# A change to a kernel

A Trainium2 kernel in Tile. Each change is traced through the code before it is run; then its result is given, and at the end why.

## The inputs

From the reference program:

~~~python
D_MODEL = 1024
BATCH = 1
SEQ = 2048
DEPTH = 1
CTX_LEN = 256
GRID_W = 64
N_HEADS = 8
HEAD_DIM = 64
D_ATT = N_HEADS * HEAD_DIM
WIN_ROWS_MAX = 8
WIN_COLS = 16
D_CONV = 512
CONV_WIDTH = 31
N_GROUPS = 4
EXPERTS_PER_GROUP = 8
N_EXPERTS = N_GROUPS * EXPERTS_PER_GROUP
TOP_K_IN_GROUP = 2
D_EXPERT = 512
MOE_BLOCK = 128
NORM_EPS = 1e-6
NEG_INF = -1e30
Q0 = 0
K0 = Q0 + D_ATT
V0 = K0 + D_ATT
GLU0 = V0 + D_ATT
GA0 = GLU0 + 2 * D_CONV
GB0 = GA0 + D_MODEL
D_IN = GB0 + D_MODEL
kernel_name = "hybrid_natten_conformer_hmoe_dit"
_drawn_inputs = setup_inputs
def setup_inputs(seed: int = 0) -> dict:
    key = jax.random.key(seed)
    ks = jax.random.split(key, 25)
    L, D = DEPTH, D_MODEL
    def nrm(k, shape, s):
        return jax.random.normal(k, shape, jnp.float32) * s
    return {
        "x": nrm(ks[0], (BATCH, SEQ, D), 1.0),
        "c": nrm(ks[1], (BATCH, D), 1.0),
        "ctx": nrm(ks[2], (BATCH, CTX_LEN, D), 1.0),
        "c_ctx": nrm(ks[3], (D,), 1.0),
        "w_mod": nrm(ks[4], (L, D, 6 * D), 0.5 * D ** -0.5),
        "b_mod": nrm(ks[5], (L, 6 * D), 0.01),
        "norm_mix": 1.0 + nrm(ks[6], (L, D), 0.02),
        "w_in": nrm(ks[7], (L, D, D_IN), D ** -0.5),
        "rpb": nrm(ks[8], (L, N_HEADS, 2 * WIN_ROWS_MAX - 1, 2 * WIN_COLS - 1), 0.1),
        "w_att_out": nrm(ks[9], (L, D_ATT, D), D_ATT ** -0.5),
        "conv_w": nrm(ks[10], (L, CONV_WIDTH, D_CONV), CONV_WIDTH ** -0.5),
        "conv_b": nrm(ks[11], (L, D_CONV), 0.01),
        "conv_ln_g": 1.0 + nrm(ks[12], (L, D_CONV), 0.02),
        "conv_ln_b": nrm(ks[13], (L, D_CONV), 0.01),
        "w_conv_out": nrm(ks[14], (L, D_CONV, D), D_CONV ** -0.5),
        "w_o": nrm(ks[15], (L, D, D), D ** -0.5),
        "norm_ffn": 1.0 + nrm(ks[16], (L, D), 0.02),
        "w_router_group": nrm(ks[17], (L, D, N_GROUPS), D ** -0.5),
        "b_router_group": nrm(ks[18], (L, N_GROUPS), 0.01),
        "w_router_expert": nrm(ks[19], (L, D, N_EXPERTS), D ** -0.5),
        "b_router_expert": nrm(ks[20], (L, N_EXPERTS), 0.01),
        "w_exp_gate": nrm(ks[21], (L, N_EXPERTS, D, D_EXPERT), D ** -0.5),
        "w_exp_up": nrm(ks[22], (L, N_EXPERTS, D, D_EXPERT), D ** -0.5),
        "w_exp_down": nrm(ks[23], (L, N_EXPERTS, D_EXPERT, D), D_EXPERT ** -0.5),
        "final_norm": 1.0 + nrm(ks[24], (D,), 0.02),
    }
def setup_inputs(seed=0):
    import zlib
    import numpy as np
    out = dict(_drawn_inputs(seed))
    spreads = {}
    factors = {'ctx': 3.399,
     'b_mod': 5.087,
     'norm_mix': 8.0,
     'rpb': 8.0,
     'conv_b': 8.0,
     'conv_ln_g': 8.0,
     'conv_ln_b': 8.0,
     'norm_ffn': 4.938,
     'b_router_group': 8.0,
     'b_router_expert': 8.0,
     'final_norm': 2.852}
    for name, (base, spread) in spreads.items():
        noise = np.random.default_rng([zlib.crc32(name.encode()), seed]).standard_normal(out[name].shape)
        drawn = base * np.exp(spread * noise) if base else spread * noise
        out[name] = __import__('jax').numpy.asarray(drawn.astype(out[name].dtype))
    for name, factor in factors.items():
        out[name] = (out[name] * factor).astype(out[name].dtype)
    return out
~~~

## The kernel

This version passes the check below. Parts that the changes do not touch are left out, as marked.

~~~python
from contextlib import ExitStack
import concourse.bass as bass
import concourse.tile as tile
from concourse import mybir
F32 = mybir.dt.float32
F32R = mybir.dt.float32r
BF16 = mybir.dt.bfloat16
I32 = mybir.dt.int32
AF = mybir.ActivationFunctionType
OP = mybir.AluOpType
AX = mybir.AxisListType
PSUM = bass.MemoryType.PSUM
DRAM = bass.MemoryType.DRAM
S, D, CTX = 2048, 1024, 256
H, HD = 8, 64
NE, DE = 32, 512
NCH, CW = 4, 512
CT, NT = 256, 2
GB, DB, WS = 10, 4, 11
POOL_LO = (("g", 1), ("d", 2))
SK = S + CTX
TAPS = 31
EPS = 1e-6
BIG = 1e30
def _f(ap):
    return ap.bitcast(F32)
class Net:
    def __init__(self, ctx, tc, I, out, scratch):
        self.ctx, self.tc, self.nc = ctx, tc, tc.nc
        self.I, self.out, self.scratch = I, out, scratch
        nc = tc.nc
        self.V, self.A, self.P, self.T, self.SY = nc.vector, nc.scalar, nc.gpsimd, nc.tensor, nc.sync
    def split(self, hi, lo, src):
        self.A.activation(out=hi, in_=src, func=AF.Copy)
        self.V.tensor_tensor(out=lo, in0=src, in1=_f(hi), op=OP.subtract)
    def rstd(self, pool, ss, n, scale):
        V = self.V
        a = pool.tile([128, n], F32, name="rs_a")
        V.tensor_scalar(out=a, in0=ss, scalar1=scale, scalar2=EPS, op0=OP.mult, op1=OP.add)
        r = pool.tile([128, n], F32, name="rs_r")
        self.A.activation(out=r, in_=a, func=AF.Sqrt)
        y = pool.tile([128, n], F32, name="rs_y")
        V.reciprocal(out=y, in_=r)
        V.tensor_tensor(out=r, in0=y, in1=y, op=OP.mult)
        V.tensor_tensor(out=r, in0=r, in1=a, op=OP.mult)
        V.tensor_scalar(out=r, in0=r, scalar1=-0.5, scalar2=1.5, op0=OP.mult, op1=OP.add)
        V.tensor_tensor(out=y, in0=y, in1=r, op=OP.mult)
        return y
    def constants(self):
        ctx, tc, V, P, SY, I = self.ctx, self.tc, self.V, self.P, self.SY, self.I
        cp = self.cp = ctx.enter_context(tc.tile_pool(name="const", bufs=1))
        diff = cp.tile([128, 128], F32, name="diff")
        P.iota(diff, pattern=[[1, 128]], base=0, channel_multiplier=-1, allow_small_or_imprecise_dtypes=True)
        self.ident = cp.tile([128, 128], F32, name="ident")
        V.tensor_scalar(out=self.ident, in0=diff, scalar1=0.0, scalar2=None, op0=OP.is_equal)
        self.tri = cp.tile([128, 128], BF16, name="tri")
        V.tensor_scalar(out=self.tri, in0=diff, scalar1=0.0, scalar2=None, op0=OP.is_gt)
        self.ones = cp.tile([128, 128], BF16, name="ones")
        V.memset(self.ones, 1.0)
        self.mod = cp.tile([128, 48], F32, name="mod")
        self.modc = cp.tile([128, 16], F32, name="modc")
        self.small = {}
        for n, w in (("norm_mix", 8), ("norm_ffn", 8), ("conv_b", 4), ("conv_ln_g", 4), ("conv_ln_b", 4),
                     ("b_mod", 48)):
            t = cp.tile([128, w], F32, name=n)
            self.nc.scalar.dma_start(out=t, in_=I[n])
            self.small[n] = t
        t = cp.tile([128, 4, TAPS], F32, name="conv_w")
        self.nc.scalar.dma_start(out=t, in_=I["conv_w"])
        self.small["conv_w"] = t
    def mod_tiles(self, pool, jkp, js, scb, with_ctx):
        V, A, P, SY, I = self.V, self.A, self.P, self.SY, self.I
        for j in js:
            w = pool.tile([128, D], F32, name="wmod", bufs=4)
            SY.dma_start(out=w, in_=I["w_mod_t"][j])
            scr = jkp.tile([128, D], F32, name="junk")
            V.scalar_tensor_tensor(out=scr, in0=w, scalar=1.0, in1=scb[:, 0, :], op0=OP.mult, op1=OP.mult,
                                   accum_out=self.mod[:, j:j + 1])
            if with_ctx:
                pr = pool.tile([128, D], F32, name="mprod", bufs=2)
                P.tensor_tensor(out=pr, in0=w, in1=scb[:, 1, :], op=OP.mult)
                A.activation(out=pr, in_=pr, func=AF.Copy, accum_out=self.modc[:, j:j + 1])
    def stage_a(self, wcp):
        ctx, tc, nc = self.ctx, self.tc, self.nc
        V, A, P, T, SY, I = self.V, self.A, self.P, self.T, self.SY, self.I
        sc = self.scratch
        self.q_s = sc("q_s", [2, 4, 128, S], F32)
        self.k_s = sc("k_s", [2, 4, 128, SK], F32)
        self.v_s = sc("v_s", [H, 128, SK // 128, 128], F32)
        self.ga_s = sc("ga_s", [8, 128, S], F32)
        self.gb_s = sc("gb_s", [8, 128, S], F32)
        self.y_s = sc("y_s", [4, 128, S], F32)
        st, s3 = ExitStack(), ExitStack()
        tpp = st.enter_context(tc.tile_pool(name="tp", bufs=2, space=PSUM))
        pjp = st.enter_context(tc.tile_pool(name="pj", bufs=4, space=PSUM))
        jkp = s3.enter_context(tc.tile_pool(name="jk", bufs=1, space=PSUM))
        xp = s3.enter_context(tc.tile_pool(name="x", bufs=2, side="right"))
        mod, modc, small, ident = self.mod, self.modc, self.small, self.ident
        with tc.tile_pool(name="mod", bufs=1) as mp:
            scb = mp.tile([128, 2, D], F32, name="scb")
            SY.dma_start(out=scb, in_=bass.AP(tensor=I["cc"].tensor, offset=I["cc"].offset,
                                              ap=[[0, 128], [D, 2], [1, D]]))
            A.activation(out=scb, in_=scb, func=AF.Silu)
            self.mod_tiles(mp, jkp, list(range(8, 16)) + list(range(8)), scb, True)
        hp = st.enter_context(tc.tile_pool(name="h", bufs=1))
        hTh, hTl = [], []
        for c in range(NCH):
            hTh.append(hp.tile([128, 8, CW], F32R, name=f"hTh{c}"))
            hTl.append(hp.tile([128, 8, CW], F32R, name=f"hTl{c}"))
        wp = st.enter_context(tc.tile_pool(name="w", bufs=2))
        s2 = ExitStack()
        op = s2.enter_context(tc.tile_pool(name="o", bufs=2))
        cxp = s3.enter_context(tc.tile_pool(name="hc", bufs=1, side="right"))
        hTh.append(cxp.tile([128, 8, CTX], F32R, name="hTh4"))
        hTl.append(cxp.tile([128, 8, CTX], F32R, name="hTl4"))
        AB = {}
        def ab(key, m):
            bm = small["b_mod"]
            a = self.cp.tile([128, 8], F32, name="a1" + key)
            b = self.cp.tile([128, 8], F32, name="b1" + key)
            V.tensor_tensor(out=a, in0=m[:, 8:16], in1=bm[:, 8:16], op=OP.add)
            V.scalar_tensor_tensor(out=a, in0=a, scalar=1.0, in1=small["norm_mix"], op0=OP.add, op1=OP.mult)
            V.tensor_tensor(out=b, in0=m[:, 0:8], in1=bm[:, 0:8], op=OP.add)
            AB[key] = a, b
        def load_chunk(c):
            src, nt, key = (I["x"], 4, "x") if c < NCH else (I["ctx"], 2, "c")
            base = c * 4 if c < NCH else 0
            ss = xp.tile([128, 4], F32, name="ss")
            xs = []
            for t in range(nt):
                x = xp.tile([128, D], F32, name="xt", bufs=4)
                nc.scalar.dma_start(out=x, in_=src[(base + t) * 128:(base + t + 1) * 128, :])
                j = jkp.tile([128, D], F32, name="junk")
                A.activation(out=j, in_=x, func=AF.Square, accum_out=ss[:, t:t + 1])
                xs.append(x)
            return xs, ss, nt, key
        def norm_chunk(c, loaded):
            xs, ss, nt, key = loaded
            a1, b1 = AB[key]
            r = self.rstd(xp, ss[:, :nt], nt, 1.0 / D)
            for t in range(nt):
                V.tensor_scalar(out=xs[t], in0=xs[t], scalar1=r[:, t:t + 1], scalar2=None, op0=OP.mult)
            w = nt * 128
            for k in range(8):
                p = tpp.tile([128, CW], F32, name="tp")
                for t in range(nt):
                    T.transpose(p[:, t * 128:(t + 1) * 128], xs[t][:, k * 128:(k + 1) * 128], ident)
                f = xp.tile([128, CW], F32, name="hf")
                A.activation(out=f[:, :w], in_=p[:, :w], func=AF.Identity, scale=a1[:, k:k + 1], bias=b1[:, k:k + 1])
                V.tensor_copy(out=hTh[c][:, k, :], in_=f[:, :w])
                V.tensor_tensor(out=hTl[c][:, k, :], in0=f[:, :w], in1=_f(hTh[c][:, k, :]), op=OP.subtract)
        def load_w(m):
            f = wp.tile([128, 8, 128], F32, name="wf", bufs=1)
            SY.dma_start(out=f, in_=I["w_in"][m])
            h = wp.tile([128, 8, 128], F32R, name="wh")
            l = wp.tile([128, 8, 128], F32R, name="wl")
            A.activation(out=h, in_=f, func=AF.Copy)
            P.tensor_tensor(out=l, in0=f, in1=_f(h), op=OP.subtract)
            return h, l
        def project(w, c):
            n = CW if c < NCH else CTX
            p = pjp.tile([128, CW], F32, name="pj")
# ... lines 163 to 167 left out
        def do_qk(dst, i, w, c, scale):
            p, n = project(w, c)
            h = op.tile([128, CW], F32R, name="oh")
            l = op.tile([128, CW], F32R, name="ol")
            if scale == 1.0:
                self.split(h[:, :n], l[:, :n], p)
            else:
                A.activation(out=h[:, :n], in_=p, func=AF.Copy, scale=scale)
                V.scalar_tensor_tensor(out=l[:, :n], in0=p, scalar=scale, in1=_f(h[:, :n]), op0=OP.mult, op1=OP.subtract)
            SY.dma_start(out=dst[0, i, :, c * CW:c * CW + n], in_=_f(h[:, :n]))
            SY.dma_start(out=dst[1, i, :, c * CW:c * CW + n], in_=_f(l[:, :n]))
        def do_v(i, w, c):
            p, n = project(w, c)
            nt = n // 128
            f = xp.tile([128, CW], F32, name="hf")
            A.activation(out=f[:, :n], in_=p, func=AF.Copy)
            q = tpp.tile([128, CW], F32, name="tp")
            for t in range(nt):
                T.transpose(q[:, t * 128:(t + 1) * 128], f[:, t * 128:(t + 1) * 128], ident)
            o = xp.tile([128, 4, 2, 128], F32R, name="vs")
# ... lines 188 to 191 left out
        filler = []
        def pop(n):
            for _ in range(n):
                if filler:
                    filler.pop(0)()
        def conv_block(i, u):
            acc = up.tile([128, S], F32, name="cacc")
            cw = small["conv_w"]
            def tap(t):
                if t == 0:
                    V.tensor_scalar(out=acc, in0=u[:, 0:S], scalar1=cw[:, i, 0:1], scalar2=small["conv_b"][:, i:i + 1],
                                    op0=OP.mult, op1=OP.add)
                else:
                    V.scalar_tensor_tensor(out=acc, in0=u[:, t:t + S], scalar=cw[:, i, t:t + 1], in1=acc,
                                           op0=OP.mult, op1=OP.add)
                if t == TAPS - 1:
                    SY.dma_start(out=self.y_s[i], in_=acc)
            for t in range(TAPS):
                filler.append(lambda t=t: tap(t))
        def do_glu(i, u, wa, wg, c):
            pa, n = project(wa, c)
            pg, _ = project(wg, c)
            g = sgp.tile([128, CW], F32, name="sg")
            A.activation(out=g, in_=pg, func=AF.Sigmoid)
            V.tensor_tensor(out=u[:, 15 + c * CW:15 + (c + 1) * CW], in0=pa, in1=g, op=OP.mult)
        def do_gate(dst, i, w, c):
            p, n = project(w, c)
            g = sgp.tile([128, CW], F32, name="sg")
            A.activation(out=g, in_=p, func=AF.Sigmoid)
            SY.dma_start(out=dst[i, :, c * CW:(c + 1) * CW], in_=g)
        lc = {0: load_chunk(0)}
        wk = [load_w(4), load_w(5)]
        ab("x", mod)
        for c in range(NCH + 1):
            if c < NCH:
                lc[c + 1] = load_chunk(c + 1)
            if c == NCH:
                ab("c", modc)
            norm_chunk(c, lc.pop(c))
            for i in range(2):
                do_qk(self.k_s, i, wk[i], c, 1.0)
        for i in range(2, 4):
            w = load_w(4 + i)
            for c in range(NCH + 1):
                do_qk(self.k_s, i, w, c, 1.0)
        for i in range(4):
            w = load_w(8 + i)
            for c in range(NCH + 1):
                do_v(i, w, c)
# ... lines 241 to 246 stand in the diff
            V.memset(u[:, 0:15], 0.0)
            V.memset(u[:, S + 15:S + 30], 0.0)
            wa, wg = load_w(12 + i), load_w(16 + i)
            for c in range(NCH):
                do_glu(i, u, wa, wg, c)
                pop(4)
            conv_block(i, u)
            w = load_w(i)
            for c in range(NCH):
                do_qk(self.q_s, i, w, c, -0.125)
                pop(2)
        for i in range(8):
            w = load_w(28 + i)
            for c in range(NCH):
                do_gate(self.gb_s, i, w, c)
                pop(4)
        pop(len(filler))
        s4.close()
        s2.close()
        s2, s4 = ExitStack(), ExitStack()
        sgp = s2.enter_context(tc.tile_pool(name="sg", bufs=2))
        self.bias_source(s4.enter_context(tc.tile_pool(name="bs", bufs=1, side="right")))
        norm = self.conv_norm(s4.enter_context(tc.tile_pool(name="cn", bufs=2, side="right")), tpp)
        jkp = s4.enter_context(tc.tile_pool(name="jk2", bufs=1, space=PSUM))
        dots = self.mod_rest(s4.enter_context(tc.tile_pool(name="mr", bufs=1, side="right")), jkp)
        while norm or dots:
            filler += norm[:2] + dots[:1]
            norm, dots = norm[2:], dots[1:]
        for i in range(8):
            w = load_w(20 + i)
            if i == 6:
                pop(len(filler))
                s4.close()
                self.conv_weights(wcp())
            for c in range(NCH):
                do_gate(self.ga_s, i, w, c)
                pop(4)
        s2.close()
        st.close()
    def conv_norm(self, p, tp):
        V, A, T, SY = self.V, self.A, self.T, self.SY
        ident, small = self.ident, self.small
        z_s = self.z_s = self.scratch("z_s", [4, 128, S], F32)
        steps = []
        def chunk(c):
            cs = slice(c * CW, (c + 1) * CW)
            X = {}
            def load():
                X["y"] = p.tile([128, 4, CW], F32, name="yt", bufs=1)
                SY.dma_start(out=X["y"], in_=self.y_s[:, :, cs].rearrange("i p n -> p i n"))
                X["mv"] = p.tile([128, 4, 2], F32, name="mv", bufs=1)
                X["x"] = p.tile([128, 4, CW], F32, name="cx", bufs=1)
            def stats(t):
                q = tp.tile([128, CW], F32, name="tp")
                for i in range(4):
                    T.transpose(q[:, i * 128:(i + 1) * 128], X["y"][:, i, t * 128:(t + 1) * 128], ident)
# ... lines 303 to 306 left out
            def norm():
                mv = X["mv"]
                r = self.rstd(p, mv[:, :, 1], 4, 1.0)
                for t in range(4):
                    x = X["x"][:, t, :]
                    V.tensor_scalar(out=x, in0=x, scalar1=mv[:, t, 0:1], scalar2=r[:, t:t + 1], op0=OP.subtract,
                                    op1=OP.mult)
            def swish(i):
                q = tp.tile([128, CW], F32, name="tp")
                for t in range(4):
                    T.transpose(q[:, t * 128:(t + 1) * 128], X["x"][:, t, i * 128:(i + 1) * 128], ident)
                z = p.tile([128, CW], F32, name="z", bufs=2)
                A.activation(out=z, in_=q, func=AF.Silu, scale=small["conv_ln_g"][:, i:i + 1],
# ... lines 320 to 323 left out
            steps.append(norm)
# ... lines 325 to 328 left out
    def conv_weights(self, p):
        A, P, SY, I = self.A, self.P, self.SY, self.I
        self.w_conv = []
        raw = self.conv_raw = lambda: p.tile([128, 4, CT], F32, name="raw", bufs=2)
        for k in range(4):
            f = raw()
            SY.dma_start(out=f, in_=I["w_conv"][:, k, :].rearrange("p (a b) -> p a b", a=4))
# ... lines 336 to 338 left out
            A.activation(out=h, in_=f, func=AF.Copy)
# ... lines 340 to 344 left out
        self.SY.dma_start(out=f, in_=self.z_s[:, :, c * CT:(c + 1) * CT].rearrange("i p n -> p i n"))
        return f
    def stage_conv(self, between):
        tc = self.tc
        V, A, P, T, SY = self.V, self.A, self.P, self.T, self.SY
        self.ycg_s = self.scratch("ycg_s", [8, 128, S], F32)
        NC = S // CT
        with ExitStack() as st:
            p = st.enter_context(tc.tile_pool(name="cv", bufs=2, side="right"))
            pp = st.enter_context(tc.tile_pool(name="cpp", bufs=4, space=PSUM))
# ... lines 355 to 359 left out
            def parts(f, lo=P):
                zh = p.tile([128, 4, CT], F32R, name="zh")
                zl = p.tile([128, 4, CT], F32R, name="zl")
                A.activation(out=zh, in_=f, func=AF.Copy)
                lo.tensor_tensor(out=zl, in0=f, in1=_f(zh), op=OP.subtract)
                return zh, zl
            st.enter_context(tc.manual_schedule())
# ... lines 367 to 370 left out
            for c in range(NC):
                zh, zl = Z.pop(c)
                for m in range(8):
                    x = c * 8 + m
                    q = pp.tile([128, CW], F32, name="co")[:, 0:CT]
# ... lines 376 to 380 left out
                    g = G.pop(x)
                    V.tensor_tensor(out=g, in0=q, in1=g, op=OP.mult)
# ... lines 383 to 391 left out
    def bias_source(self, p):
        V, SY, I = self.V, self.SY, self.I
        pd = self.scratch("pd", [H, 15, 128], F32)
        r = p.tile([120, 31], F32, name="rp")
        SY.dma_start(out=r, in_=I["rpb"])
        t = p.tile([120, 128], F32, name="rpad")
        V.memset(t, 0.0)
        V.tensor_scalar(out=t[:, 48:79], in0=r, scalar1=-1.0, scalar2=None, op0=OP.mult)
        SY.dma_start(out=pd.rearrange("h r c -> (h r) c"), in_=t)
        n = 15 * 128
        self.sk = self.scratch("sk", [H, 64 * (n + 1)], F32)
        self.nc.scalar.dma_start(
            out=bass.AP(tensor=self.sk.tensor, offset=self.sk.offset, ap=[[64 * (n + 1), H], [n + 1, 64], [1, n]]),
            in_=bass.AP(tensor=pd.tensor, offset=pd.offset, ap=[[n, H], [0, 64], [1, n]]))
    def attention_start(self, hp, kp):
        V, P, SY = self.V, self.P, self.SY
        ck = kp.tile([128, 64], F32, name="ck")
        P.iota(ck, pattern=[[1, 64]], base=0, channel_multiplier=0, allow_small_or_imprecise_dtypes=True)
# ... lines 410 to 413 left out
        V.tensor_scalar(out=cs, in0=cs, scalar1=0.0, scalar2=48.0, op0=OP.max, op1=OP.min)
        cm = kp.tile([128, 64], F32, name="cm")
        c2 = kp.tile([128, 64], F32, name="c2")
        V.tensor_scalar(out=ck, in0=ck, scalar1=cs, scalar2=None, op0=OP.subtract)
        V.tensor_scalar(out=c2, in0=ck, scalar1=0.0, scalar2=None, op0=OP.is_ge)
        V.scalar_tensor_tensor(out=c2, in0=ck, scalar=15.5, in1=c2, op0=OP.is_lt, op1=OP.mult)
        V.tensor_scalar(out=cm, in0=c2, scalar1=-BIG, scalar2=BIG, op0=OP.mult, op1=OP.add)
# ... lines 421 to 460 left out
        self.at = HS, load_head, Ps, PTs
# ... lines 462 to 465 left out
    def stage_attention(self, ap):
        tc = self.tc
        V, A, P, T, SY, I = self.V, self.A, self.P, self.T, self.SY, self.I
        ident = self.ident
# ... lines 470 to 472 left out
        with ExitStack() as st:
            wp = st.enter_context(tc.tile_pool(name="aw", bufs=2))
            sp = st.enter_context(tc.tile_pool(name="as", bufs=2, space=PSUM))
            tp = st.enter_context(tc.tile_pool(name="at", bufs=2, space=PSUM))
            op = st.enter_context(tc.tile_pool(name="ao", bufs=2, space=PSUM))
            den = {}
            def qk(n):
# ... lines 480 to 499 left out
                for x, (a, b, y) in enumerate(parts):
                    V.tensor_tensor_reduce(out=sb[:, a:b], in0=sf[:, a:b], in1=y.rearrange("p a b -> p (a b)"), scale=1.0,
                                           scalar=mc[:, x - 1:x] if x else BIG, op0=OP.add, op1=OP.min,
                                           accum_out=mc[:, x:x + 1])
                return h, j, w, sb, mc[:, x:x + 1]
            def probs(n, x):
                h, j, w, sb, mc = x
                p = Ps[n % NP].rearrange("p a b -> p (a b)")
                A.activation(out=p[:, 0:w], in_=sb[:, 0:w], func=AF.Exp, scale=-1.0, bias=mc,
                             accum_out=den[h][:, j:j + 1])
            def trans(n):
# ... lines 511 to 519 left out
                for blocks, i in (([2, 3, 4, 5], b0), (second, i0)):
                    m = len(blocks)
                    t = tp.tile([128, 4, 128], F32, name="t")
                    for x, b in enumerate(blocks):
                        T.transpose(t[:, x, :], p[:, b, :], ident)
                    self.split(th[:, i:i + m, cols], tl[:, i:i + m, cols], t[:, :m, :])
            def pv(g):
# ... lines 527 to 547 left out
                def out():
                    r = (h % 2) * 64
                    w = wp.tile([64, 256], F32, name="ot")
                    A.activation(out=w, in_=O[0][64:128], func=AF.Copy)
# ... lines 552 to 554 left out
            def normalise(b, c):
# ... lines 556 to 562 left out
                def scale():
                    t = tp.tile([128, 4, 128], F32, name="t")
                    for x in range(4):
                        T.transpose(t[:, x, :], rx[:, x].rearrange("p a b -> p (a b)"), ident)
                    z = att[:, b, c * CW:(c + 1) * CW]
                    V.tensor_tensor(out=z, in0=z, in1=t.rearrange("p a b -> p (a b)"), op=OP.mult)
                return [spread, lambda: None, scale]
            def load_out(k):
                h = ap.tile([128, D], F32R, name=f"wah{k}")
                l = ap.tile([128, D], F32R, name=f"wal{k}")
                for half in range(2):
                    c = slice(half * CW, (half + 1) * CW)
                    f = wp.tile([128, 4, 2, 64], F32, name="rx").rearrange("p a b c -> p (a b c)")
                    SY.dma_start(out=f, in_=I["w_att"][:, k, c])
                    P.tensor_copy(out=h[:, c], in_=f)
                    P.tensor_tensor(out=l[:, c], in0=f, in1=_f(h[:, c]), op=OP.subtract)
                self.w_att.append((h, l))
            self.w_att = []
            steps = []
            N = H * 16
            st.enter_context(tc.manual_schedule())
            cur = None
            for n in range(-2, N + 2):
# ... lines 586 to 597 left out
                    cur[1]()
                    cur[2]()
                    h, gg = divmod((n - 3) // 2, 8)
                    if h % 2 and gg % 2:
                        steps += normalise(h // 2, gg // 2)
                if steps:
                    steps.pop(0)()
                if n in (8, 11, 14, 25):
                    load_out(len(self.w_att))
            for f in steps:
                f()
    def mod_rest(self, p, jkp):
        V, A, SY, I = self.V, self.A, self.SY, self.I
        mod, small = self.mod, self.small
        self.rows = self.scratch("rows", [4, D], F32)
        scb = p.tile([128, D], F32, name="scb2", bufs=1)
        SY.dma_start(out=scb, in_=I["cc"][0:1, :].to_broadcast([128, D]))
        A.activation(out=scb, in_=scb, func=AF.Silu)
        def dot(j):
            w = p.tile([128, D], F32, name="wmod2", bufs=3)
            SY.dma_start(out=w, in_=I["w_mod_t"][j])
            scr = jkp.tile([128, D], F32, name="junk")
            V.scalar_tensor_tensor(out=scr, in0=w, scalar=1.0, in1=scb, op0=OP.mult, op1=OP.mult,
                                   accum_out=mod[:, j:j + 1])
        def finish():
            V.tensor_tensor(out=mod[:, 16:48], in0=mod[:, 16:48], in1=small["b_mod"][:, 16:48], op=OP.add)
            v4 = p.tile([128, 4, 8], F32, name="v4", bufs=1)
            V.tensor_copy(out=v4[:, 0], in_=mod[:, 16:24])
            V.scalar_tensor_tensor(out=v4[:, 1], in0=mod[:, 32:40], scalar=1.0, in1=small["norm_ffn"], op0=OP.add,
                                   op1=OP.mult)
            V.tensor_copy(out=v4[:, 2], in_=mod[:, 24:32])
            V.tensor_copy(out=v4[:, 3], in_=mod[:, 40:48])
            SY.dma_start(out=self.rows.rearrange("r (k p) -> p r k", p=128), in_=v4)
        return [lambda j=j: dot(j) for j in range(16, 48)] + [finish]
    def stage_out(self):
        ctx, tc, nc = self.ctx, self.tc, self.nc
        V, A, P, T, SY, I = self.V, self.A, self.P, self.T, self.SY, self.I
        sc, ident, att = self.scratch, self.ident, self.att
# ... lines 636 to 641 left out
        with ExitStack() as st:
            wp = st.enter_context(tc.tile_pool(name="ow", bufs=1))
            p = st.enter_context(tc.tile_pool(name="ot", bufs=2))
            rp = st.enter_context(tc.tile_pool(name="rt", bufs=2))
            tp = st.enter_context(tc.tile_pool(name="otp", bufs=2, space=PSUM))
            pp = st.enter_context(tc.tile_pool(name="opp", bufs=4, space=PSUM))
            lp = st.enter_context(tc.tile_pool(name="olp", bufs=1, space=PSUM))
            wa, wo = self.w_att, []
            def load_o(k):
# ... lines 651 to 653 left out
                SY.dma_start(out=f, in_=I["w_o"][:, k, :])
                A.activation(out=h, in_=f, func=AF.Copy)
# ... lines 656 to 661 left out
            SY.dma_start(out=wrf, in_=I["w_r"])
            br = wp.tile([128, 36], F32, name="br")
            SY.dma_start(out=br, in_=I["b_r"].to_broadcast([128, 36]))
# ... lines 665 to 700 left out
            def merge(m, ahl, gy, mhl):
                (ah, al), (g, y), (mh, ml) = ahl, gy, mhl
                q = pp.tile([128, CW], F32, name="pp")[:, :CT]
# ... lines 704 to 708 left out
                V.tensor_tensor(out=g, in0=q, in1=g, op=OP.mult)
                P.tensor_tensor(out=g, in0=g, in1=y, op=OP.add)
                return lambda: self.split(mh[:, m, :], ml[:, m, :], g)
            def tokens_in(c, t):
                x = p.tile([128, D], F32, name="xo", bufs=2)
                SY.dma_start(out=x, in_=I["x"][(c * NT + t) * 128:(c * NT + t + 1) * 128, :])
                return x
            def out_half(t, half, mhl, x):
                mh, ml = mhl
                ts, hs = slice(t * 128, (t + 1) * 128), slice(half * CW, (half + 1) * CW)
                q = pp.tile([128, CW], F32, name="pp")
# ... lines 720 to 723 left out
                xm = p.tile([128, CW], F32, name="xm", bufs=1)
                V.tensor_tensor(out=xm, in0=q, in1=g1r[:, hs], op=OP.mult)
                V.tensor_tensor(out=x[:, hs], in0=xm, in1=x[:, hs], op=OP.add)
            def tokens_out(c, t, x):
# ... lines 728 to 731 left out
                A.activation(out=h, in_=x, func=AF.Square, accum_out=ss)
                r = self.rstd(rp, ss, 1, 1.0 / D)
                V.scalar_tensor_tensor(out=h, in0=x, scalar=r, in1=a2r, op0=OP.mult, op1=OP.mult)
# ... lines 735 to 737 left out
            def turn(k, hs):
                q = tp.tile([128, CT], F32, name="tp")
                for t in range(NT):
                    T.transpose(q[:, t * 128:(t + 1) * 128], hs[t][:, k * 128:(k + 1) * 128], ident)
# ... lines 742 to 753 left out
                q = tp.tile([128, CT], F32, name="tp")
# ... lines 755 to 771 left out
            def route(c, l):
                gl, el = l[:, :, 0:4], l[:, :, 4:36]
                og, gm, _ = first_max(gl, 4, d4, "g")
# ... lines 775 to 803 left out
                q = tp.tile([128, CT], F32, name="tp")
# ... lines 805 to 891 left out
    def stage_moe(self):
        ctx, tc, nc = self.ctx, self.tc, self.nc
        V, A, P, T, SY, I = self.V, self.A, self.P, self.T, self.SY, self.I
        ident = self.ident
        IO = bass.IndirectOffsetOnAxis
        with ExitStack() as st:
            cp = st.enter_context(tc.tile_pool(name="mc", bufs=1))
# ... lines 899 to 901 left out
            tp = st.enter_context(tc.tile_pool(name="mtp", bufs=4, space=PSUM))
# ... lines 903 to 910 left out
            slot = cp.tile([128, NE, 2], F32, name="slot")
# ... lines 912 to 918 left out
            _, nblk = nc.values_load_multi_w_load_instructions(
# ... lines 920 to 952 left out
            def block(e, x, mid, between):
# ... lines 954 to 961 left out
                for half in range(2):
# ... lines 963 to 975 left out
                    V.scalar_tensor_tensor(out=z, in0=z, scalar=slot[:, e, 1:2], in1=q[:, 1, :], op0=OP.mult, op1=OP.mult)
# ... lines 977 to 979 left out
                qs = [yp.tile([128, CW], F32, name=f"y{half}") for half in range(2)]
                for k in range(4):
                    h, l = WD[e][k]
                    for half, q in enumerate(qs):
                        c = slice(half * CW, (half + 1) * CW)
# ... lines 985 to 990 left out
                V.tensor_tensor(out=y[:, 0:CW], in0=qs[0], in1=g2r[:, 0:CW], op=OP.mult)
                A.activation(out=y[:, CW:D], in_=qs[1], func=AF.Copy)
                P.tensor_tensor(out=y[:, CW:D], in0=y[:, CW:D], in1=g2r[:, CW:D], op=OP.mult)
                add_rows(y, 128, ids[:, e:e + 1])
            def rows_t64(x):
                t = tp.tile([128, 8, 64], F32, name="t")
                for k in range(8):
                    T.transpose(t[:, k, :], x[:, k * 128:(k + 1) * 128], ident[0:64, 0:64])
                self.split(xo[:, :, 0:64], xo[:, :, 64:128], t)
            def block64(e, idx, w):
# ... lines 1001 to 1007 left out
                def turn(half):
                    t = tp.tile([128, 8, 64], F32, name="t")
                    for k in range(2):
                        T.transpose(t[:, k, :], ps[0:64, half * 256 + k * 128:half * 256 + (k + 1) * 128],
                                    ident[0:64, 0:64])
                    ks = slice(2 * half, 2 * half + 2)
                    self.split(pah[:, ks, 0:64], pah[:, ks, 64:128], t[:, 0:2, :])
                for half in range(2):
                    q = gp.tile([128, 2, 256], F32, name="g")
                    for n in range(4):
                        h, l = WG[e][4 * half + n]
                        for j in range(2):
                            k, c = 2 * n + j, slice(j * CW, (j + 1) * CW)
                            pair(q, xo[:, k, :], h[:, c], l[:, c], k == 0, k == 7)
                        if half and n == 2:
                            turn(0)
                    s = p.tile([64, 2, 256], F32, name="s", bufs=1)
                    for j in range(2):
                        A.activation(out=s[:, j, :], in_=q[64:128, j, :], func=AF.Copy)
                        V.tensor_tensor(out=s[:, j, :], in0=q[0:64, j, :], in1=s[:, j, :], op=OP.add)
                    A.activation(out=s[:, 0, :], in_=s[:, 0, :], func=AF.Silu)
                    V.scalar_tensor_tensor(out=ps[0:64, half * 256:half * 256 + 256], in0=s[:, 0, :], scalar=w,
                                           in1=s[:, 1, :], op0=OP.mult, op1=OP.mult)
                y = p.tile([128, D], F32, name="y", bufs=1)
                qs = [yp.tile([128, CW], F32, name=f"y{half}") for half in range(2)]
                for ks in ((0, 1), (2, 3)):
                    if ks[0]:
                        turn(1)
                    for half, q in enumerate(qs):
                        c = slice(half * CW, (half + 1) * CW)
# ... lines 1038 to 1040 left out
                for half, q in enumerate(qs):
                    c = slice(half * CW, (half + 1) * CW)
                    A.activation(out=y[0:64, c], in_=q[64:128], func=AF.Copy)
                    V.tensor_tensor(out=y[0:64, c], in0=q[0:64], in1=y[0:64, c], op=OP.add)
                P.tensor_tensor(out=y[0:64], in0=y[0:64], in1=g2r[0:64], op=OP.mult)
                add_rows(y, 64, idx)
            st.enter_context(tc.manual_schedule())
# ... lines 1048 to 1055 left out
            x, steps = rows_t(xg.pop(0))
            steps[0]()
            steps[1]()
            for e in range(NE):
# ... lines 1060 to 1073 left out
                nx, steps = rows_t(xg.pop(e + 1)) if more else (None, [lambda: None] * 2)
                block(e, x, mid, steps)
                x = nx
                with tc.If(nblk[e] > 2):
                    gather(yo[1], ido[:, 1, e:e + 1])
                    block64(e, ido[:, 0, e:e + 1], slo[:, 0, e, 1:2])
                    with tc.If(nblk[e] > 3):
                        rows_t64(yo[1])
                        block64(e, ido[:, 1, e:e + 1], slo[:, 1, e, 1:2])
                        with tc.If(nblk[e] > 4):
                            with tc.For_i(4, nblk[e], 1) as b:
                                sl = p.tile([64, 2], F32, name="sl", bufs=1)
                                SY.dma_start(out=sl, in_=self.tab_s.rearrange("(p e) c -> p e c", e=NE)[bass.ds(b * 64, 64), e, :])
                                si = p.tile([64, 1], I32, name="si", bufs=1)
                                V.tensor_copy(out=si, in_=sl[:, 0:1])
                                gather(yo[1], si[:, 0:1])
                                rows_t64(yo[1])
                                block64(e, si[:, 0:1], sl[:, 1:2])
    def stage_end(self):
        tc, nc = self.tc, self.nc
        V, A, SY, I = self.V, self.A, self.SY, self.I
        with tc.tile_pool(name="fin", bufs=4) as p:
            fn = p.tile([128, D], F32, name="fn", bufs=1)
            SY.dma_start(out=fn, in_=I["final_norm"].to_broadcast([128, D]))
            for t in range(S // 128):
                x = p.tile([128, D], F32, name="fx", bufs=6)
                (SY if t % 2 else nc.scalar).dma_start(out=x, in_=self.acc_s[t * 128:(t + 1) * 128, :])
                j = p.tile([128, D], F32, name="fj")
                ss = p.tile([128, 1], F32, name="fs")
                A.activation(out=j, in_=x, func=AF.Square, accum_out=ss)
                r = self.rstd(p, ss, 1, 1.0 / D)
                V.scalar_tensor_tensor(out=j, in0=x, scalar=r, in1=fn, op0=OP.mult, op1=OP.mult)
                SY.dma_start(out=self.out[t * 128:(t + 1) * 128, :], in_=j)
_INS = ["x", "ctx", "cc", "w_mod_t", "b_mod", "norm_mix", "w_in", "rpb", "w_att", "conv_w", "conv_b", "conv_ln_g",
        "conv_ln_b", "w_conv", "w_o", "norm_ffn", "w_r", "b_r", "w_gu", "w_d", "final_norm"]
def _layout(np, i):
    a = {k: np.asarray(v) for k, v in i.items()}
    o = {}
    col = lambda v, n: np.ascontiguousarray(v.reshape(n, 128).T)
    o["x"] = a["x"].reshape(S, D)
    o["ctx"] = a["ctx"].reshape(CTX, D)
    o["cc"] = np.stack([a["c"].reshape(D), a["c_ctx"].reshape(D)])
    o["w_mod_t"] = np.ascontiguousarray(a["w_mod"][0].T).reshape(48, 128, D)
    o["b_mod"] = col(a["b_mod"][0], 48)
    o["norm_mix"] = col(a["norm_mix"][0], 8)
    o["norm_ffn"] = col(a["norm_ffn"][0], 8)
    o["w_in"] = np.ascontiguousarray(a["w_in"][0].reshape(8, 128, 36, 128).transpose(2, 1, 0, 3))
    o["rpb"] = a["rpb"][0].reshape(120, 31)
    kp = lambda w, k: np.ascontiguousarray(w.reshape(k, 128, -1).transpose(1, 0, 2))
    o["w_att"] = kp(a["w_att_out"][0], 4)
    o["w_conv"] = kp(a["w_conv_out"][0], 4)
    o["w_o"] = kp(a["w_o"][0], 8)
    o["conv_w"] = np.ascontiguousarray(a["conv_w"][0].reshape(TAPS, 4, 128).transpose(2, 1, 0))
    for n in ("conv_b", "conv_ln_g", "conv_ln_b"):
        o[n] = col(a[n][0], 4)
    o["w_r"] = kp(np.concatenate([a["w_router_group"][0], a["w_router_expert"][0]], axis=1), 8)
    o["b_r"] = np.concatenate([a["b_router_group"][0], a["b_router_expert"][0]])[None]
    gu = np.stack([a["w_exp_gate"][0], a["w_exp_up"][0]], axis=2).reshape(NE, 4, 2, 128, 2, 2, 256)
    o["w_gu"] = np.ascontiguousarray(gu.transpose(0, 5, 1, 3, 2, 4, 6)).reshape(NE, 8, 128, D)
    o["w_d"] = a["w_exp_down"][0].reshape(NE, 4, 128, D)
    o["final_norm"] = a["final_norm"].reshape(1, D)
    return o
def build(tc, I, out, scratch=None, stop=None):
    with ExitStack() as ctx:
        if scratch is None:
            dp = ctx.enter_context(tc.tile_pool(name="dram", bufs=1, space=DRAM))
            scratch = lambda n, s, d: dp.tile(s, d, name=n)
        net = Net(ctx, tc, I, out, scratch)
        net.constants()
        sc, sh = ExitStack(), ExitStack()
        net.stage_a(lambda: sc.enter_context(tc.tile_pool(name="cw", bufs=1, side="right")))
# ... lines 1145 to 1147 left out
        net.attention_start(hp, sh.enter_context(tc.tile_pool(name="ak", bufs=1)))
# ... lines 1149 to 1152 left out
        with tc.tile_pool(name="att", bufs=1, side="right") as ap:
# ... lines 1154 to 1166 left out
def kernel(**inputs):
    import numpy as np
    import concourse.bacc as bacc
    from concourse.bass_utils import run_bass_kernel_spmd
    laid = _layout(np, inputs)
    nc = bacc.Bacc("TRN2", target_bir_lowering=False, num_devices=1)
    arrays, I = {}, {}
    for n in _INS:
        v = np.ascontiguousarray(laid[n])
        arrays[f"in_{n}_dram"] = v
        I[n] = nc.dram_tensor(f"in_{n}_dram", v.shape, mybir.dt.from_np(v.dtype), kind="ExternalInput").ap()
    out = nc.dram_tensor("out_0_dram", (S, D), F32, kind="ExternalOutput").ap()
    with tile.TileContext(nc) as tc:
        build(tc, I, out)
    r = run_bass_kernel_spmd(nc, [arrays], core_ids=[0])
    return r.results[0]["out_0_dram"].reshape(1, S, D)
~~~

## The check

Each version is built for the chip and then run in the instruction-level simulator with its race detector on. The run must end, and the outputs must be finite and agree with the reference within bounds. A version can fail by a data race, a semaphore race, a deadlock, NaN or inf, wrong values, a read of memory that it has not written, or a refusal by the build. The simulator fills memory that was never written with NaN and refuses most reads of bytes that still belong to an earlier tile. Tile gives a tile its slot at its first write; tiles of one tag take their slots in the order in which the code first writes them, while other ready work may be reordered; a deadlock over slots is found when the kernel is built. The race detector takes semaphore waits and drains, with what follows from them, as order. Queue order serves between TensorE's matmuls and transposes, except in the row-tile case below; on another engine it does not order a compute instruction's write after an earlier compute instruction's read, whatever the distance. It also counts as data races, when nothing orders them, two engines on one PSUM bank and 32-partition quadrant, reads included; two matmuls from different row tiles of one tiling mode into one bank and quadrant; and two Pool instructions in which different Q7 cores both read or both write the same 16 partitions, the cores being counted from each operand's start partition. A wait on an engine's compute instruction covers its earlier compute instructions. Most reads of SBUF or PSUM bytes last written under another tensor's name are refused, padding included.

## Change 1, to the kernel above

~~~diff
--- before.py
+++ after.py
@@ -241,6 +241,7 @@
         s3.close()
         s4 = ExitStack()
         sgp = s2.enter_context(tc.tile_pool(name="sg", bufs=2))
+        st.enter_context(tc.manual_schedule())
         up = s4.enter_context(tc.tile_pool(name="u", bufs=2, side="right"))
         for i in range(4):
             u = up.tile([128, S + 30], F32, name="u")
~~~

### Trace

1. The diff has one hunk. In `stage_a`, after `s3.close()` and the opening of `sgp`, it adds `st.enter_context(tc.manual_schedule())`. It adds no tile, bank, operand or index. It alters the ordering mode for everything traced from there until `st.close()`: the GLU/q loop, the `gb` gates, `bias_source`, the conv norm, `mod_rest`, the `ga` gates and `conv_weights`. Tags first written under it, DRAM scratch aside: `u`, `cacc`, `sg`, `wf`, `wh`, `wl`, `oh`, `ol`, `pj`, and later those of `bs`, `cn`, `mr`, `jk2` and `cw`.

2. Meaning of the mode. In this kernel the call stands before hand-pipelined loops (`for n in range(-2, N + 2)` in attention, `Z.pop(c)` and `G.pop(x)` in conv, `rows_t(xg.pop(e + 1))` in MoE), where the author places each step. It is read here as: each engine's instructions keep the written order. The code before the hunk stays under the scheduler, which may move ready work past an instruction that waits for a slot. The question for each tag is therefore whether, in written order, a new first write comes before the last access of the tile whose slot it needs.

3. Weights. `wh` and `wl` have two bufs, `wf` one. Each trip takes `wa, wg = load_w(12 + i), load_w(16 + i)`, which fill both slots. `w = load_w(i)` comes after all four `do_glu` calls, so `wa`'s last matmul is already written. The next trip's `load_w(12 + i)` takes `wg`'s slot, and `load_w(16 + i)` takes `w`'s after its four `do_qk` calls. `wf` is read by the copy and the subtract before the next load. These close.

4. Projection tiles. `pj` has four bufs. `do_glu` holds two, both read by the Sigmoid and the multiply in the same call; `do_qk` and `do_gate` hold one. `sg`, `oh` and `ol` are consumed in the call that writes them. These close in written order.

5. Tag `u`, two bufs. Its first write is `V.memset(u[:, 0:15], 0.0)` at the top of trip i. Its last readers are the 31 taps that `conv_block(i, u)` queues; they are traced only when `pop` runs them. The pops are counted by hand:
   - Trip 0: `filler` is empty during the four `pop(4)` calls. `conv_block` then adds 31, and four `pop(2)` calls run 8. Total 8.
   - Trip 1: 16 in the GLU loop, 31 added, 8 in the q loop. Total 32, so block 0 has finished and block 1 has run tap 0.
   - Trip 2: the memset of u2 needs u0's slot. u0's last tap was pop 31, already written, so this closes. Then 16 and 8 more: total 56.
   - Trip 3: the memset of u3 needs u1's slot. Block 1 occupies pops 32 to 62. Only 56 have run, so taps 25 to 30 of block 1, pops 57 to 62, are still in `filler`.

6. Could another engine free u1? Every tap is a `V.tensor_scalar` or `V.scalar_tensor_tensor` reading `u[:, t:t + S]`, and the memset is on V as well. The remaining six taps are first written in trip 3's `pop(4)` calls: four after `do_glu(3, ..., c=0)`, two after c=1. Both places follow the memset. In written order the memset waits for the release of u1, and the release waits for six V instructions that stand behind that memset. This is a cycle within one queue. Before the hunk the scheduler could issue those taps only if they were ready and allowed ahead of the waiting memset, which the reordering permits: their inputs, u1 and `cacc`, exist already.

7. Tag `cacc`, two bufs. acc2 first writes at pop 63, after block 0's store at pop 31. acc3 first writes at pop 94, after block 1's store at pop 62. This tag closes.

8. The later part. `pop(len(filler))` empties the queue before `s4.close()`, and again at `i == 6` before the second `s4.close()`. `wmod2` has three bufs and each `dot` consumes its own tile. The step order of `conv_norm` is partly left out. Nothing printed there adds a second fault.

9. Weighing. No new access, space or operand appears, so a race, a refusal for space and wrong values have no source in the printed lines. The slot cycle on `u` at trip 3 follows from fixed counts (56 run against 62 needed) and does not depend on timing. It rests on the mode keeping written order on V. A slot deadlock is found when the kernel is built, so the forecast is a deadlock at the memset of the fourth `u`.

Verdict before the run: it deadlocks (chance of passing: 6 in 100).

### Result

The version deadlocked.

~~~text
DeadlockException: Deadlock detected!
Tile u_3284 (needed by I-3285, InstMemset from kernel.py::248) is waiting for a slot of tag 'u' (without tag= or offset=, a tile's tag is its name) of pool 'u' (bufs=2); all of that tag's slots are held by u_2519, u_2902.
Tile pj_3471 (needed by I-3472, InstMatmult from kernel.py::164) is waiting for a slot of tag 'pj' (without tag= or offset=, a tile's tag is its name) of pool 'pj' (bufs=4); all of that tag's slots are held by pj_3299, pj_3356, pj_3414, pj_3439.
Tile sg_3464 (needed by I-3465, InstActivation from kernel.py::215) is waiting for a slot of tag 'sg' (without tag= or offset=, a tile's tag is its name) of pool 'sg' (bufs=2); all of that tag's slots are held by sg_3349, sg_3406.
If the tiles on a line above must be live at the same time, raise bufs= for their tag or give some of them another tag.
  line 1180, in kernel: with tile.TileContext(nc) as tc:
~~~

## Trying a fix

Steps 5 and 6 found this: u_2519 and u_2902 are u1 and u2, and I-3285 is the fourth `u` memset. The pj_3471 and sg_3464 waits follow, since V's multiplies stand behind it. Block 1's six taps must be written first; popping them there needs no third buffer.

~~~diff
--- before.py
+++ after.py
@@ -245,4 +245,5 @@
         up = s4.enter_context(tc.tile_pool(name="u", bufs=2, side="right"))
         for i in range(4):
+            pop(len(filler) - TAPS)
             u = up.tile([128, S + 30], F32, name="u")
             V.memset(u[:, 0:15], 0.0)
~~~

At the four trip tops `filler` holds 0, 23, 30 and 37 taps, so the new call pops none, none, none and six. Total pops reach 62 before the fourth memset, which ends block 1. No slot, bank or byte is added, and `cacc` keeps its order: block 2 starts at pop 63. The remaining risk is a second slot cycle in the later part under written order, above all in the left-out step order of `conv_norm`; the printed tags there close. Chance of passing: 87 in 100.

The patched version passed the check.

The run confirms that popping the six taps before the fourth memset clears the cycle, and that the later part, left-out steps of `conv_norm` included, builds and passes under the mode; it was not run on a chip. The patch cures the fault for the check and keeps the whole change. It writes those six taps before the fourth memset and no longer between trip 3's `do_glu` calls. By count, `pop(3)` in the q loop would serve too, untested.

## Why change 1 failed

Under the added `manual_schedule()`, a tile's first write must not wait for a slot whose last user stands behind that write in the same engine's queue, or depends on work that does. A last user written later on another engine makes no cycle by itself. Here the memset and the six taps are all on V. Before the change only the scheduler's freedom to issue the six ready taps ahead of the waiting memset protected the loop, whose counts were the same.

On a chip. The build stops while the instructions are being ordered, so no program exists and nothing reaches a chip.

The trace in hindsight. Steps 5 and 6 decided it and hold: the counts, and memset and taps both on V.

Step 1 has one false phrase, "Tags first written under it", for `wf`, `wh`, `wl`, `oh`, `ol` and `pj`: `load_w(4)` and the `do_qk(self.k_s, ...)` calls write those tags before the hunk.

Step 2's reading of the mode was taken from other loops; the deadlock and the patched version's pass both support it. Step 8 leaned on left-out lines of `conv_norm`. The deadlock did not test it, but the patched version keeps the mode over that part and passed. The `pj` and `sg` waits do not contradict step 4, since they stand behind the stuck V queue.

To carry over. When manual scheduling is extended over a loop with deferred work, count for each rotating tag whether the last deferred reader is written before the first write of the tile that takes its slot. Where it is not, the build deadlocks if that reader stands behind the first write in the same queue or depends on work that does.
